# A change to a kernel

A Trainium2 kernel in Tile for eight cores. Each change is traced through the code before it is run; then its result is given, and at the end why.

## The inputs

From the reference program:

~~~python
D_MODEL = 1024
BATCH = 1
SEQ = 1024
DEPTH = 2
N_MIXERS = 2
D_TOK = 3 * D_MODEL // 4
D_MEM = D_MODEL - D_TOK
HG_EXPAND = 128
HG_HEADS = D_TOK // HG_EXPAND
HG_VDIM = D_TOK // HG_HEADS
HG_CHUNK = 64
GM_CHUNK = 128
GM_GROUPS = 6
GM_GDIM = D_TOK // GM_GROUPS
MEM_LEN = 256
MEM_HEADS = 4
MEM_HDIM = D_MEM // MEM_HEADS
D_FF = -(-8 * D_MODEL // (3 * 256)) * 256
N_A = (DEPTH + 1) // 2
N_B = DEPTH // 2
EPS = 1e-6
kernel_name = "hybrid_hgrn2_gmlp_memxattn"
_first_inputs = setup_float32
_narrow_inputs = setup_float32
~~~

The reference program's inputs, by name, type and shape, before any split over the cores:

~~~text
x: bfloat16 [1, 1024, 1024]
mem: bfloat16 [1, 256, 1024]
mix_norm: bfloat16 [2, 1024]
mem_norm: bfloat16 [2, 1024]
w_mem_kv: bfloat16 [2, 1024, 512]
w_out: bfloat16 [2, 1024, 1024]
hg_w_in: bfloat16 [1, 1024, 3328]
hg_lb: bfloat16 [3, 768]
hg_onorm: bfloat16 [1, 768]
gm_w_in: bfloat16 [1, 1024, 1792]
gm_ln_g: bfloat16 [1, 768]
gm_ln_b: bfloat16 [1, 768]
gm_ws: bfloat16 [1, 6, 128, 128]
gm_bs: bfloat16 [1, 6, 128]
ffn_norm: bfloat16 [2, 1024]
w_ffn_in: bfloat16 [2, 1024, 5632]
w_ffn_out: bfloat16 [2, 2816, 1024]
final_norm: bfloat16 [1024]
~~~

## The kernel

This version passes the check below.

~~~python
import numpy as np
import concourse.bass as bass
import concourse.tile as tile
from concourse import mybir
from concourse.replica_groups import get_cc_xor_peer_info
from concourse.libnrt import logical_to_physical_core_id, PhysicalAddress, get_dma_mask_from_physical
BF = mybir.dt.bfloat16
F32 = mybir.dt.float32
H16 = mybir.dt.float16
U16 = mybir.dt.uint16
ACTF = mybir.ActivationFunctionType
ALU = mybir.AluOpType
AX = mybir.AxisListType
P = 128
D = 1024
KO = 8
NB = 2
T = 256
HPC = 3
DT = 384
FF = 2816
FH = 1408
NFT = 11
EPS = 1e-6
CHUNKS = [(0, 3), (3, 3), (6, 3), (9, 2)]
def input_shard_spec():
    return {
        "x": (None, ("core_a", "core_b"), None),
        "w_ffn_out": (None, "hbm", None),
    }
def _tables():
    tab = np.zeros((8, 20), np.float32)
    for r in range(8):
        j = r // 2
        for i in range(4):
            for m in range(4):
                tab[r, i * 4 + m] = 1.0 if i < m < j else 0.0
            tab[r, 16 + i] = 0.0 if i < j else -1.0e4
    cst = np.zeros((P, 128 + 32), np.float32)
    cst[:, 0:128] = np.eye(P)
    return tab, cst
def _peer(arm, rank):
    base = arm.logical - arm.logical % 8
    phys = logical_to_physical_core_id(base + rank, arm.node_id_4)
    pa = PhysicalAddress.from_phys(phys, node_id=arm.node_id_4)
    return dict(pid=pa.pnc, routing_id=pa.rid, dma_engine_mask=get_dma_mask_from_physical(arm.pa.phys, phys))
def kernel(tc, ins, outs):
    nc = tc.nc
    PSUM = bass.MemoryType.PSUM
    pools = [
        tc.tile_pool(name="cst", bufs=1),
        tc.tile_pool(name="wts", bufs=1),
        tc.tile_pool(name="act", bufs=1),
        tc.tile_pool(name="wrk", bufs=2),
        tc.tile_pool(name="ps", bufs=1, space=PSUM),
    ]
    from contextlib import ExitStack
    with ExitStack() as es:
        cst, wts, act, wrk, ps = [es.enter_context(p) for p in pools]
        _body(tc, nc, ins, outs, cst, wts, act, wrk, ps)
def _body(tc, nc, ins, outs, cst, wts, act, wrk, ps):
    V, S, PE, G, SY = nc.vector, nc.scalar, nc.tensor, nc.gpsimd, nc.sync
    tab_np, _ = _tables()
    tab = nc.inline_tensor(tab_np, name="grp_tab")
    STW = 3 * 128 + 6
    st_s = act.tile([P, STW], BF, name="st_s")
    st_r = act.tile([P, 4, STW], BF, name="st_r")
    px = [act.tile([P, D], BF, name=f"px{b}") for b in range(NB)]
    rx = [[act.tile([P, D], BF, name=f"rx{e}{b}") for b in range(NB)] for e in range(2)]
    rx = rx + rx
    ls_s = [act.tile([P, 2], F32, name=f"ls_s{b}") for b in range(NB)]
    ls_r = [act.tile([P, 2], F32, name=f"ls_r{b}") for b in range(NB)]
    gat = [act.tile([P, 3, D], BF, name=f"gat{b}") for b in range(NB)]
    ones = cst.tile([P, 256], BF, name="ones")
    V.memset(ones[:], 1.0)
    ident32 = cst.tile([P, P], F32, name="ident32")
    V.memset(ident32[:], 0.0)
    tri = cst.tile([P, P], F32, name="tri")
    V.memset(tri[:], 1.0)
    rows = cst.tile([48, P], BF, name="rows")
    for n_, name in enumerate(("mix_norm", "ffn_norm", "mem_norm")):
        G.dma_start(out=rows[16 * n_:16 * n_ + 16, :], in_=ins[name][:, :].rearrange("l (k p) -> (l k) p", p=P))
    G.affine_select(out=ident32[:], in_=ident32[:], compare_op=ALU.not_equal, fill=1.0, base=0,
                    pattern=[[-1, P]], channel_multiplier=1)
    G.affine_select(out=tri[:], in_=tri[:], compare_op=ALU.is_ge, fill=0.0, base=0,
                    pattern=[[1, P]], channel_multiplier=-1)
    mhalf = cst.tile([P, 4], F32, name="mhalf")
    V.memset(mhalf[:], -0.5)
    gv = [gat[b][:].rearrange("p a b -> p (a b)").bitcast(F32) for b in range(NB)]
    V.memset(gv[0], 0.0)
    ident = cst.tile([P, P], BF, name="ident")
    ident16 = cst.tile([P, P], H16, name="ident16")
    V.tensor_copy(ident[:], ident32[:])
    V.tensor_copy(ident16[:], ident32[:])
    G.memset(st_r[:].rearrange("p a b -> p (a b)").bitcast(F32), 0.0)
    V.memset(gv[1][:, 0:840], 0.0)
    G.memset(gv[1][:, 840:1536], 0.0)
    shared = [st_r[:], ls_r[0][:], ls_r[1][:], gat[0][:], gat[1][:]] + [rx[e][b][:] for e in range(2) for b in range(NB)]
    with tc.collective(replica_groups=[list(range(8))], shared_outs=shared, sems=31) as cc:
        ET = mybir.EngineType
        with tc.manual_schedule(engines={ET.PE, ET.Activation, ET.DVE, ET.Pool, ET.SP}):
            _main(tc, nc, ins, outs, cst, wts, act, wrk, ps, cc, tab,
                  st_s, st_r, px, rx, ls_s, ls_r, gat, ident32, tri, ones, rows, ident, ident16, mhalf)
def _main(tc, nc, ins, outs, cst, wts, act, wrk, ps, cc, tab, st_s, st_r, px, rx, ls_s, ls_r, gat, ident32, tri, ones, rows, ident, ident16, mhalf):
    V, S, PE, G, SY = nc.vector, nc.scalar, nc.tensor, nc.gpsimd, nc.sync
    POOL = mybir.EngineType.Pool
    sem_st, sem_g = cc.sems[0], [[cc.sems[11], cc.sems[12]], [cc.sems[29], cc.sems[30]]]
    sem_ls = [cc.sems[1], cc.sems[2]]
    sem_x = [[[cc.sems[[3, 13, 21][p] + 2 * e + b] for p in range(3)] for b in range(NB)] for e in range(4)]
    def bank(tag, dt=F32, name=None):
        n = 512 if dt == F32 else 1024
        return ps.tile([P, n], dt, tag=tag, bufs={"mm": 3, "acc": 3, "tr": 1, "wu": 1}[tag], name=name or tag)
    xb = [act.tile([P, D], BF, tag=f"xf{b}", name=f"xb{b}") for b in range(NB)]
    SY.dma_start(out=xb[0][:], in_=ins["x"][0, 0:P, :])
    S.dma_start(out=xb[1][:], in_=ins["x"][0, P:2 * P, :])
    S.preload_act_table_set("natural_log_exp_and_others")
    pid = SY.snap(SY.partition_id())
    h = SY.snap(pid % 2)
    h384 = SY.snap(h * DT)
    h128 = SY.snap(h * P)
    h1408 = SY.snap(h * FH)
    w0 = ins["hg_w_in"][0]
    w1 = ins["gm_w_in"][0]
    dmas = []
    def wdma(out, in_):
        d = SY.dma_start(out=out, in_=in_)
        if len(dmas) >= 6:
            tc.add_manual_dep(d.ins, dmas[-6].ins.name,
                              mybir.DependencyInfo(mybir.DependencyClass.Sync, mybir.DependencyReason.DATA), reason="few in flight")
        dmas.append(d)
    def ko(ap):
        return ap.rearrange("(o p) n -> p o n", p=P)
    def slot(name):
        return wts.tile([P, KO * DT], BF, tag="wch", bufs=13, name=name)
    def cols_load(name, parts):
        t = slot(name)
        v = t[:].rearrange("p (o n) -> p o n", o=KO)
        for c, n, src in parts:
            m = 4 if n > P else 2
            for q in range(m):
                o = slice(q * KO // m, (q + 1) * KO // m)
                wdma(v[:, o, c:c + n], ko(src)[:, o, :])
        return v
    row4 = cst.tile([4, DT], BF, name="row4")
    SY.dma_start(out=row4[0:3, :], in_=ins["hg_lb"][:, bass.ds(h384, DT)])
    SY.dma_start(out=row4[3:4, :], in_=ins["hg_onorm"][0:1, bass.ds(h384, DT)])
    wf = cols_load("wf", [(0, DT, w0[:, bass.ds(h384 + 768, DT)])])
    memb = [act.tile([P, D], BF, tag="xbn", bufs=2, name=f"memb{b}") for b in range(2)]
    for b in range(2):
        SY.dma_start(out=memb[b][:], in_=ins["mem"][0, b * P:(b + 1) * P, :])
    wv = cols_load("wv", [(0, DT, w0[:, bass.ds(h384 + 1536, DT)])])
    wq = cols_load("wq", [(0, DT, w0[:, bass.ds(h384, DT)])])
    wm = []
    for l in range(2):
        qsrc = [(0, P, w0[:, bass.ds(h128 + 3072, P)])] if l == 0 else []
        wm.append(cols_load(f"wm{l}", qsrc + [(P, P, ins["w_mem_kv"][l][:, bass.ds(h128, P)]),
                                       (2 * P, P, ins["w_mem_kv"][l][:, bass.ds(h128 + 256, P)])]))
    wg = cols_load("wg", [(0, DT, w0[:, bass.ds(h384 + 2304, DT)])])
    tabt = cst.tile([P, 20], F32, name="tabt")
    SY.dma_start(out=tabt[:], in_=tab[bass.ds(pid, 1), :].broadcast_to([P, 20]))
    def load_wo(l):
        w = slot(f"wo{l}")
        v = w[:].rearrange("p (k n) -> p k n", k=3)
        m = wts.tile([P, D], BF, tag="wom", bufs=2, name=f"wom{l}")
        src = ins["w_out"][l, bass.ds(h384, DT), :].rearrange("(k p) n -> p k n", p=P)
        for k in range(3):
            wdma(v[:, k, :], src[:, k, :])
        wdma(m[:], ins["w_out"][l, bass.ds(h128 + 768, P), :])
        return lambda k, c: v[:, k, c] if k < 3 else m[:, c]
    def load_ffi(l):
        r = []
        for (c0, n) in CHUNKS:
            r.append([cols_load(f"ffi{l}{c0}{gu}", [(0, n * P, ins["w_ffn_in"][l][:, bass.ds(h1408 + (gu * FF + c0 * P), n * P)])])
                      for gu in range(2)])
        return r
    def load_ffo(l):
        r = []
        for (c0, n) in CHUNKS:
            v = slot(f"ffo{l}{c0}")[:].rearrange("p (k n) -> p k n", k=3)
            for k in range(n):
                wdma(v[:, k, :], ins["w_ffn_out"][l, (c0 + k) * P:(c0 + k + 1) * P, :])
            r.append(v)
        return r
    wo0 = load_wo(0)
    lng = cst.tile([P, 2, DT], BF, name="lng")
    SY.dma_start(out=lng[:, 0, :], in_=ins["gm_ln_g"][0:1, bass.ds(h384, DT)].broadcast_to([P, DT]))
    SY.dma_start(out=lng[:, 1, :], in_=ins["gm_ln_b"][0:1, bass.ds(h384, DT)].broadcast_to([P, DT]))
    h3 = SY.snap(h * 3)
    wsr = cst.tile([P, HPC, P], BF, name="wsr")
    SY.dma_start(out=wsr[:], in_=ins["gm_ws"][0, bass.ds(h3, 3), :, :].rearrange("g t s -> t g s"))
    bsr = cst.tile([1, DT], BF, name="bsr")
    SY.dma_start(out=bsr[:], in_=ins["gm_bs"][0:1, bass.ds(h3, 3), :].rearrange("o g t -> o (g t)"))
    gfin = cst.tile([P, D], BF, name="gfin")
    SY.dma_start(out=gfin[:], in_=ins["final_norm"][0:D].unsqueeze(0).broadcast_to([P, D]))
    ffi0 = load_ffi(0)
    ffo0 = load_ffo(0)
    wv1 = cols_load("wv1", [(0, DT, w1[:, bass.ds(h384 + 768, DT)])])
    wqm1 = wts.tile([P, KO, P], BF, tag="wom", bufs=2, name="wqm1")
    wdma(wqm1[:], ko(w1[:, bass.ds(h128 + 1536, P)]))
    wu1 = cols_load("wu1", [(0, DT, w1[:, bass.ds(h384, DT)])])
    wo1 = load_wo(1)
    ffi1 = load_ffi(1)
    ffo1 = load_ffo(1)
    def rsqrt(out, in_, eps, scale=1.0):
        t = wrk.tile([P, 4], F32, tag="rsq", bufs=4, name="rsq")
        n = in_.shape[-1]
        V.tensor_scalar(t[:, 0:n], in_, scale, eps, ALU.mult, ALU.add)
        G.tensor_tensor(out, t[:, 0:n], mhalf[:, 0:n], ALU.pow)
    def n_sq(xt):
        ss = wrk.tile([P, 1], F32, tag="ss", bufs=3, name="ss")
        junk = wrk.tile([P, D], BF, tag="junk", bufs=1, name="junk")
        S.activation(junk[:], xt, ACTF.Square, accum_out=ss[:])
        return ss
    def n_rs(ss):
        r = wrk.tile([P, 1], F32, tag="rstd", bufs=4, name="rstd")
        rsqrt(r[:], ss[:], EPS, 1.0 / D)
        return r
    def n_xn(xt, r, out=None):
        xn = out if out is not None else wrk.tile([P, D], H16, tag="xn", bufs=2, name="xn")[:]
        V.tensor_scalar(xn, xt, r[:], None, ALU.mult)
        return xn
    def t_half(xn, half, tag="mm"):
        pt = bank(tag)
        for k in range(4):
            kk = half * 4 + k
            PE.matmul(pt[:, k * P:(k + 1) * P], lhsT=xn[:, kk * P:(kk + 1) * P], rhs=ident16[:], start=True, stop=True)
        return pt
    def t_evac(pt, half, g, out):
        V.tensor_tensor(out[:, half * 4:half * 4 + 4, :], pt[:].rearrange("p (k t) -> p k t", k=4),
                        g[:, half * 4:half * 4 + 4].unsqueeze(2).to_broadcast([P, 4, P]), ALU.mult)
    def norm_T(xn, g, out):
        for half in range(2):
            t_evac(t_half(xn, half), half, g, out)
    def hT_tile(b, name):
        return act.tile([P, KO, P], H16, tag=f"hT{b}", name=name)
    def mm_k(out, w, c0, n, rhs):
        for k in range(KO):
            PE.matmul(out, lhsT=w[:, k, c0:c0 + n], rhs=rhs[:, k, :], start=(k == 0), stop=(k == KO - 1))
    def send_pair(dst, src, sem, wait=2200):
        for arm in tc.SwitchCoreId([POOL], n=128):
            cc.remote_dma(dst, src, remote_sem=sem, **_peer(arm, (arm.logical % 8) ^ 1))
        cc.wait_inc(sem, 16, acquire=[dst], expected_ns=wait)
    wbank = bank("wu")
    def warm(n):
        for _ in range(n):
            PE.matmul(wbank[:, 0:256], lhsT=ones[:, 0:P], rhs=ones[:, 0:256], start=True, stop=True)
    warm(22)
    ss = [n_sq(xb[b][:]) for b in range(NB)]
    rA = n_rs(ss[0])
    xnA = n_xn(xb[0][:], rA)
    rB = n_rs(ss[1])
    rps = bank("tr", BF)
    PE.transpose(rps[:, 0:48], rows[:], ident[0:48, 0:48])
    cols = cst.tile([P, 48], F32, name="cols")
    V.tensor_copy(cols[:], rps[:, 0:48])
    gmix = [cols[:, 0:8], cols[:, 8:16]]
    gffn = [cols[:, 16:24], cols[:, 24:32]]
    gmem = [cols[:, 32:40], cols[:, 40:48]]
    hT = [hT_tile(b, f"hT0{b}") for b in range(NB)]
    pts = [t_half(xnA, 0), t_half(xnA, 1)]
    t_evac(pts[0], 0, gmix[0], hT[0])
    xnB = n_xn(xb[1][:], rB)
    t_evac(pts[1], 1, gmix[0], hT[0])
    r4 = bank("tr", BF)
    for k in range(3):
        PE.transpose(r4[:, 4 * k:4 * k + 4], row4[:, k * P:(k + 1) * P], ident[0:4, 0:4])
    pts = [t_half(xnB, 0), t_half(xnB, 1)]
    c4 = cst.tile([P, 4, 3], F32, name="c4")
    V.tensor_copy(c4[:], r4[:, 0:12].rearrange("p (k d) -> p d k", d=4))
    hl = c4[:, 0:3, :]
    onrm = c4[:, 3, :]
    lbt = cst.tile([P, 6, 3], F32, name="lbt")
    mx = lbt[:, 0, :]
    V.tensor_tensor(mx, hl[:, 0, :], hl[:, 1, :], ALU.max)
    V.tensor_tensor(mx, mx, hl[:, 2, :], ALU.max)
    V.tensor_tensor(lbt[:, 1:4, :], hl, lbt[:, 0:1, :].to_broadcast([P, 3, 3]), ALU.subtract)
    S.activation(lbt[:, 1:4, :], lbt[:, 1:4, :], ACTF.Exp)
    S.preload_act_table_set("sigmoid_and_others")
    for half in range(2):
        t_evac(pts[half], half, gmix[0], hT[1])
    def proj_T(w, b):
        t = bank("acc")
        for i in range(HPC):
            mm_k(t[:, i * P:(i + 1) * P], w, i * P, P, hT[b])
        return t[:, 0:DT].rearrange("p (h t) -> p h t", h=HPC)
    mbig = cst.tile([P, 32], F32, name="mbig")
    mdia = cst.tile([P, 32], F32, name="mdia")
    s16 = cst.tile([P, 1], F32, name="s16")
    n16 = cst.tile([P, 1], F32, name="n16")
    mdu = cst.tile([P, 32], mybir.dt.int32, name="mdu")
    for b4 in range(4):
        G.tensor_copy(mdia[32 * b4:32 * b4 + 32, :], tri[32 * b4:32 * b4 + 32, 32 * b4:32 * b4 + 32])
    G.memset(mbig[:], 0.0)
    V.reduce_sum(s16[:], ident32[:].rearrange("p (a b c) -> p a b c", a=4, b=2)[:, :, 0, :], axis=AX.XY)
    V.tensor_scalar(n16[:], s16[:], -1.0, 1.0, ALU.mult, ALU.add)
    G.tensor_copy(mbig[:, 16:32], s16[:].to_broadcast([P, 16]))
    G.tensor_scalar(mdia[:, 16:32], mdia[:, 16:32], n16[:], None, ALU.mult)
    V.tensor_copy(mdu[:], mdia[:])
    scT = act.tile([P, NB, HPC, P], BF, name="scT")
    G.memset(scT[:].rearrange("p b h t -> p (b h t)").bitcast(F32), 0.0)
    kM = [act.tile([P, 2, 256], H16, name=f"kM{l}") for l in range(2)]
    for l in range(2):
        G.memset(kM[l][:].rearrange("p a b -> p (a b)").bitcast(F32), 0.0)
    def n_sq_v(xt):
        ss = wrk.tile([P, 1], F32, tag="ss", bufs=3, name="ssv")
        junk = wrk.tile([P, D], BF, tag="junk", bufs=1, name="junk")
        V.tensor_tensor_reduce(junk[:], xt, xt, 1.0, 0.0, ALU.mult, ALU.add, ss[:])
        return ss
    sg = act.tile([P, D], F32, tag="xr0", name="sg")[:, 0:768].rearrange("p (h t) -> p h t", h=HPC)
    fps = [proj_T(wf, b) for b in range(NB)]
    S.activation(sg[:, :, 0:P], fps[0], ACTF.Sigmoid)
    ss1 = n_sq(memb[1][:])
    S.activation(sg[:, :, P:2 * P], fps[1], ACTF.Sigmoid)
    S.preload_act_table_set("natural_log_exp_and_others")
    ssm = [n_sq_v(memb[0][:])]
    V.tensor_tensor(lbt[:, 4, :], lbt[:, 1, :], lbt[:, 2, :], ALU.add)
    V.tensor_tensor(lbt[:, 4, :], lbt[:, 4, :], lbt[:, 3, :], ALU.add)
    V.reciprocal(lbt[:, 4, :], lbt[:, 4, :])
    lb = cst.tile([P, 3, 3], F32, name="lb")
    V.tensor_tensor(lbt[:, 5, :], lbt[:, 1, :], lbt[:, 4, :], ALU.mult)
    V.tensor_scalar(lb[:, 0, :], lbt[:, 5, :], 1e-18, None, ALU.max)
    V.tensor_scalar(lb[:, 1, :], lbt[:, 5, :], -1.0, None, ALU.add)
    V.tensor_scalar(lb[:, 2, :], lbt[:, 5, :], -1.0, 1.0, ALU.mult, ALU.add)
    def mem_T_mm(k):
        pt = bank("mm")
        for u in range(2):
            for b in range(2):
                PE.matmul(pt[:, u * 256 + b * P:u * 256 + (b + 1) * P], lhsT=xm[b][:, (k + u) * P:(k + u + 1) * P], rhs=ident16[:], start=True, stop=True)
        return pt
    def mem_T_evac(l, mT, k, pt):
        for u in range(2):
            if l and u:
                V.tensor_scalar(mT[:, k + u, :], pt[:, u * 256:u * 256 + 256], gmem[l][:, k + u:k + u + 1], None, ALU.mult)
                continue
            S.activation(mT[:, k + u, :], pt[:, u * 256:u * 256 + 256], ACTF.Copy, scale=gmem[l][:, k + u:k + u + 1])
    mT0 = act.tile([P, KO, 256], H16, tag="m1", name="mT0")
    lf = [act.tile([P, DT], F32, tag=f"vg{i}", name=f"lf{i}")[:, 0:T] for i in range(2)]
    lf.append(wrk.tile([P, DT], F32, tag="sq", bufs=2, name="lf2")[:, 0:T])
    kT = act.tile([P, HPC, T], BF, tag="kT", name="kT")
    bb = act.tile([P, D], F32, tag="xr1", name="bb")[:, 0:768].rearrange("p (h t) -> p h t", h=HPC)
    for i in range(HPC):
        S.activation(lf[i], sg[:, i, :], ACTF.Ln, scale=lb[:, 2, i:i + 1], bias=lb[:, 0, i:i + 1])
        G.tensor_scalar(kT[:, i, :], sg[:, i, :], -1.0, lb[:, 1, i:i + 1], ALU.add, ALU.mult)
    ssm.append(ss1)
    rm = [n_rs(ssm[b]) for b in range(2)]
    xmt = act.tile([P, 2, D], H16, tag="m0", name="xm")
    xm = [xmt[:, b, :] for b in range(2)]
    vt = act.tile([P, NB, DT], BF, name="vt")
    def tok_proj(out, w, hTb):
        for k in range(KO):
            PE.matmul(out, lhsT=hTb[:, k, :], rhs=w[:, k, :], start=(k == 0), stop=(k == KO - 1))
    pvs = [bank("acc"), bank("acc")]
    for b in range(NB):
        tok_proj(pvs[b][:, 0:DT], wv, hT[b])
    qT = act.tile([P, HPC, T], BF, name="qT")
    pqs = [proj_T(wq, b) for b in range(2)]
    ek = act.tile([P, HPC, T], BF, tag="x32", name="ek")
    kst = act.tile([P, HPC, T], BF, tag="x16", name="kst")
    def e_kst(i):
        V.tensor_tensor(kst[:, i, :], ek[:, i, :], kT[:, i, :], ALU.mult)
    kps = [bank("mm", BF), bank("tr", BF)]
    ktk = act.tile([P, HPC, NB, P], BF, tag="kb", name="ktk")
    def state_T(i):
        t, o = kps[i // 2], (i % 2) * 256
        for b in range(NB):
            PE.transpose(t[:, o + b * P:o + (b + 1) * P], kst[:, i, b * P:(b + 1) * P], ident[:])
    for i in range(HPC):
        for b in range(NB):
            c = slice(b * P, (b + 1) * P)
            V.tensor_tensor_scan(bb[:, i, c], ones[:, 0:P], lf[i][:, c], 0.0, ALU.mult, ALU.add)
        b2 = bb[:, i, :].rearrange("p (n t) -> p n t", t=P)
        V.tensor_tensor(lf[i].rearrange("p (n t) -> p n t", t=P), b2[:, :, P - 1:P].to_broadcast([P, 2, P]), b2, ALU.subtract)
        if i < 2:
            S.activation(vt[:, i, :], pvs[i][:, 0:DT], ACTF.Copy)
        S.activation(ek[:, i, :], lf[i], ACTF.Exp)
        if i:
            e_kst(i - 1)
            state_T(i - 1)
        if i == 1:
            S.activation(qT[:, :, 0:P], pqs[0], ACTF.Copy)
    dec = act.tile([P, HPC, NB], F32, name="dec")
    blast = bb[:].rearrange("p h (b t) -> p h b t", b=NB)[:, :, :, P - 1]
    ltot = act.tile([P, HPC], F32, name="ltot")
    V.tensor_scalar(xm[0], memb[0][:], rm[0][:], None, ALU.mult)
    e_kst(2)
    S.activation(dec[:], blast, ACTF.Exp)
    S.activation(qT[:, :, P:2 * P], pqs[1], ACTF.Copy)
    V.tensor_copy(ktk[:, 0:2].rearrange("p h b k -> p (h b k)"), kps[0][:, 0:512])
    state_T(2)
    def blk(t, b, u):
        return t[:, :, b * P:(b + 1) * P].rearrange("p h (n two u) -> p h n two u", two=2, u=u)
    def blk1(t, u):
        return t[:, :, :].rearrange("p h (n two u) -> p h n two u", two=2, u=u)
    def lvl_sub(hh, b):
        n = 64 // hh
        d = wrk.tile([P, HPC, P], F32, tag="dd", bufs=6, name=f"d{hh}")
        bv, dv = blk(bb, b, hh), blk1(d, hh)
        ref = bv[:, :, :, 0, hh - 1:hh].to_broadcast([P, HPC, n, hh])
        G.tensor_tensor(dv[:, :, :, 0, :], ref, bv[:, :, :, 0, :], ALU.subtract)
        G.tensor_tensor(dv[:, :, :, 1, :], bv[:, :, :, 1, :], ref, ALU.subtract)
        return d
    def mid_sub(b):
        d = wrk.tile([P, HPC, P], F32, tag="dd", bufs=6, name="db")
        b48 = bb[:, :, b * P:(b + 1) * P].rearrange("p h (n t) -> p h n t", t=16)
        G.tensor_tensor(d[:].rearrange("p h (n t) -> p h n t", t=16), b48, b48[:, :, :, 7:8].to_broadcast([P, HPC, 8, 16]), ALU.subtract)
        return d
    def lvl_exp(d, scale=1.0, e=None):
        e = wrk.tile([P, HPC, P], BF, tag="ee", bufs=4, name="e") if e is None else e
        S.activation(e[:], d, ACTF.Exp, scale=scale)
        return e
    xs = {hh: act.tile([P, HPC, T], BF, tag=f"x{hh}", name=f"x{hh}") for hh in (64, 32)}
    def lvl_mul(hh, b, e):
        ev, ov, kv, qv_ = blk1(e, hh), blk(xs[hh], b, hh), blk(kT, b, hh), blk(qT, b, hh)
        V.tensor_tensor(ov[:, :, :, 0, :], ev[:, :, :, 0, :], kv[:, :, :, 0, :], ALU.mult)
        V.tensor_tensor(ov[:, :, :, 1, :], ev[:, :, :, 1, :], qv_[:, :, :, 1, :], ALU.mult)
    d64 = lvl_sub(64, 0)
    V.tensor_copy(ktk[:, 2].rearrange("p b k -> p (b k)"), kps[1][:, 0:256])
    V.tensor_tensor(ltot[:], blast[:, :, 0], blast[:, :, 1], ALU.add)
    V.tensor_copy(st_s[:, 384:387], ltot[:])
    V.tensor_tensor(st_s[:, 387:390], ltot[:], st_s[:, 384:387], ALU.subtract)
    SA = act.tile([P, HPC, P], BF, name="SA")
    Sps = [bank("acc") for _ in range(3)]
    def state_mm(i, b):
        o = Sps[b][:, i * P:(i + 1) * P] if i < 2 else Sps[2][:, b * P:(b + 1) * P]
        PE.matmul(o, lhsT=ktk[:, i, b, :], rhs=vt[:, b, i * P:(i + 1) * P], start=True, stop=True)
        return o
    so = {(i, b): state_mm(i, b) for b in range(NB) for i in range(2)}
    for b in range(NB):
        so[2, b] = state_mm(2, b)
    pq = bank("tr")
    mm_k(pq[:, 0:P], wm[0], 0, P, hT[0])
    mm_k(pq[:, P:2 * P], wm[0], 0, P, hT[1])
    e64 = lvl_exp(d64[:])
    S.activation(SA[:, 0:2, :], Sps[0][:, 0:256].rearrange("p (h v) -> p h v", h=2), ACTF.Copy)
    S.activation(SA[:, 2, :], Sps[2][:, 0:P], ACTF.Copy)
    for i in range(HPC):
        V.scalar_tensor_tensor(st_s[:, i * P:(i + 1) * P], SA[:, i, :], dec[:, i, 1:2], so[i, 1], ALU.mult, ALU.add)
    V.tensor_scalar(xm[1], memb[1][:], rm[1][:], None, ALU.mult)
    d32 = lvl_sub(32, 0)
    db = mid_sub(0)
    d16 = lvl_sub(16, 0)
    for arm in tc.SwitchCoreId([POOL], n=128):
        r = arm.logical % 8
        for xr_ in (2, 4, 6):
            cc.remote_dma(st_r[:, r // 2, :], st_s[:], remote_sem=sem_st, **_peer(arm, r ^ xr_))
        tot = sum(bin(_peer(arm, r ^ xr_)["dma_engine_mask"]).count("1") for xr_ in (2, 4, 6))
        assert tot == 32, tot
    cc.wait_inc(sem_st, 32, acquire=[st_r[:]])
    pms = {k: mem_T_mm(k) for k in (0, 2)}
    e32 = lvl_exp(d32[:])
    V.tensor_scalar(db[:], db[:], 80.0, -80.0, ALU.min, ALU.max)
    lvl_mul(64, 0, e64)
    e1 = lvl_exp(db[:])
    e16 = lvl_exp(d16[:])
    lvl_mul(32, 0, e32)
    mem_T_evac(0, mT0, 0, pms[0])
    e2 = lvl_exp(db[:], -1.0)
    xs[16] = act.tile([P, HPC, T], BF, tag="x16", name="x16")
    lvl_mul(16, 0, e16)
    mem_T_evac(0, mT0, 2, pms[2])
    pms[4] = mem_T_mm(4)
    pms[6] = mem_T_mm(6)
    qb = act.tile([P, HPC, T], BF, tag="vg0", name="qb")
    kb = act.tile([P, HPC, T], BF, tag="kb", name="kb")
    qst = act.tile([P, HPC, T], BF, tag="vg1", name="qst")
    bs = [slice(b * P, (b + 1) * P) for b in range(NB)]
    V.tensor_tensor(qb[:, :, bs[0]], e1[:], qT[:, :, bs[0]], ALU.mult)
    V.tensor_tensor(kb[:, :, bs[0]], e2[:], kT[:, :, bs[0]], ALU.mult)
    mem_T_evac(0, mT0, 4, pms[4])
    eq = lvl_exp(bb[:, :, bs[0]])
    qm0 = act.tile([P, T], H16, name="qm0")
    S.activation(qm0[:], pq[:, 0:256], ACTF.Copy)
    mem_T_evac(0, mT0, 6, pms[6])
    d64 = lvl_sub(64, 1)
    d32 = lvl_sub(32, 1)
    db1 = mid_sub(1)
    V.tensor_tensor(qst[:, :, bs[0]], eq[:], qT[:, :, bs[0]], ALU.mult)
    e64 = lvl_exp(d64[:])
    d16 = lvl_sub(16, 1)
    e32 = lvl_exp(d32[:])
    V.tensor_scalar(db1[:], db1[:], 80.0, -80.0, ALU.min, ALU.max)
    eB = []
    for u in range(2):
        t = act.tile([P, D], BF, tag="xbn", bufs=2, name=f"eB{u}")
        eB += [t[:, v * DT:(v + 1) * DT].rearrange("p (h t) -> p h t", h=HPC) for v in range(2)]
    vM = []
    def mem_kv_mm(l, mT):
        pk = bank("mm")
        mm_k(pk[:, 0:256], wm[l], P, P, mT)
        for mt in range(2):
            for k in range(KO):
                PE.matmul(pk[:, 256 + mt * P:256 + (mt + 1) * P], lhsT=mT[:, k, mt * P:(mt + 1) * P], rhs=wm[l][:, k, 256:384],
                          start=(k == 0), stop=(k == KO - 1))
        kk = kM[l]
        vv = act.tile([P, 2, P], H16, name=f"vM{l}")
        for hh in range(2):
            S.activation(kk[64 * hh:64 * hh + 64, hh, :], pk[64 * hh:64 * hh + 64, 0:256], ACTF.Copy)
        S.activation(vv[:], pk[:, 256:512].rearrange("p (a d) -> p a d", a=2), ACTF.Copy)
        vM.append(vv)
    ldt = act.tile([P, 4, HPC], F32, name="ldt")
    wl = act.tile([P, 2, 3, HPC], F32, name="wl")
    tmp = wrk.tile([P, 3, HPC, 4], F32, tag="wltmp", bufs=1, name="wltmp")
    def weights():
        V.tensor_tensor(ldt[:], st_r[:, :, 384:387], st_r[:, :, 387:390], ALU.add)
        V.tensor_tensor(tmp[:], ldt[:].rearrange("p m h -> p h m").unsqueeze(1).to_broadcast([P, 3, 3, 4]),
                        tabt[:, 0:12].rearrange("p (i m) -> p i m", i=3).unsqueeze(2).to_broadcast([P, 3, 3, 4]), ALU.mult)
        V.tensor_reduce(wl[:, 0], tmp[:], axis=AX.X, op=ALU.add)
        V.tensor_tensor(wl[:, 0], wl[:, 0], tabt[:, 16:19].unsqueeze(2).to_broadcast([P, 3, 3]), ALU.add)
        S.activation(wl[:, 0], wl[:, 0], ACTF.Exp)
        V.tensor_tensor(wl[:, 1], wl[:, 0], dec[:, :, 0].unsqueeze(1).to_broadcast([P, 3, 3]), ALU.mult)
    sw = act.tile([P, NB, 3, HPC, P], BF, name="sw")
    def weigh(b):
        for eng, s0, s1 in (((V, 0, 1), (G, 1, 3)) if b == 0 else ((G, 0, 3),)):
            eng.tensor_tensor(sw[:, b, s0:s1], st_r[:, s0:s1, 0:DT].rearrange("p s (h v) -> p s h v", h=HPC),
                              wl[:, b, s0:s1].unsqueeze(3).to_broadcast([P, s1 - s0, HPC, P]), ALU.mult)
    def scores_mm(b):
        x64, x32, x16 = xs[64], xs[32], xs[16]
        pa = bank("mm" if b else "acc")
        pbc = bank("mm")
        t0 = b * P
        for i in range(HPC):
            c = i * P
            PE.matmul(pa[0:64, c + 64:c + 128], lhsT=x64[:, i, t0:t0 + 64], rhs=x64[:, i, t0 + 64:t0 + 128], start=True, stop=True)
        for i in range(HPC):
            c = i * P
            for u in range(2):
                o = 64 * u
                PE.matmul(pa[o:o + 32, c + o + 32:c + o + 64], lhsT=x32[:, i, t0 + o:t0 + o + 32],
                          rhs=x32[:, i, t0 + o + 32:t0 + o + 64], start=True, stop=True)
        for i in range(HPC):
            for u in range(4):
                o = 32 * u
                PE.matmul(pbc[o:o + 32, i * 32:i * 32 + 32], lhsT=x16[:, i, t0 + o:t0 + o + 32],
                          rhs=x16[:, i, t0 + o:t0 + o + 32], start=True, stop=True, tile_position=(0, o))
        for i in range(HPC):
            for u in range(4):
                o = 32 * u
                PE.matmul(pbc[o:o + 32, 128 + i * 32:128 + i * 32 + 32], lhsT=kb[:, i, t0 + o:t0 + o + 32],
                          rhs=qb[:, i, t0 + o:t0 + o + 32], start=True, stop=True, tile_position=(0, o))
        return pa, pbc
    def scores_evac(b, pa, pbc):
        pa3 = pa[:, 0:384].rearrange("p (h t) -> p h t", h=3)
        dd = wrk.tile([P, HPC, 32], F32, tag="dcomp", bufs=2, name="dcomp")
        V.tensor_tensor(dd[:], pbc[:, 0:96].rearrange("p (h t) -> p h t", h=3), mbig[:].unsqueeze(1).to_broadcast([P, 3, 32]), ALU.mult)
        V.copy_predicated(dd[:], mdu[:].unsqueeze(1).to_broadcast([P, 3, 32]), pbc[:, 128:224].rearrange("p (h t) -> p h t", h=3))
        for u in range(4):
            o = 32 * u
            if u % 2:
                S.activation(scT[o:o + 32, b, :, o:o + 32], dd[o:o + 32, :, :], ACTF.Copy)
            else:
                G.tensor_copy(scT[o:o + 32, b, :, o:o + 32], dd[o:o + 32, :, :])
        S.activation(scT[0:64, b, :, 64:128], pa3[0:64, :, 64:128], ACTF.Copy)
        V.tensor_copy(scT[0:32, b, :, 32:64], pa3[0:32, :, 32:64])
        V.tensor_copy(scT[64:96, b, :, 96:128], pa3[64:96, :, 96:128])
    def attn_mm(l, qmb):
        pscore = bank("acc" if l else "mm")
        PE.matmul(pscore[:], lhsT=qmb, rhs=kM[l][:].rearrange("p h m -> p (h m)"), start=True, stop=True)
        return pscore[:].rearrange("p (h m) -> p h m", h=2)
    def attn_max(s3):
        nm = wrk.tile([P, 4], F32, tag="nm", bufs=2, name="nm")
        V.tensor_reduce(nm[:, 0:2], s3, axis=AX.X, op=ALU.max)
        V.tensor_scalar(nm[:, 0:2], nm[:, 0:2], -0.125, None, ALU.mult)
        return nm
    def attn_exp(s3, nm):
        pr = wrk.tile([P, 2, 256], H16, tag="pr", bufs=2, name="pr")
        for hh in range(2):
            S.activation(pr[:, hh, :], s3[:, hh, :], ACTF.Exp, scale=0.125, bias=nm[:, hh:hh + 1], accum_out=nm[:, 2 + hh:3 + hh])
        return pr
    def attn_div(nm, pr):
        V.reciprocal(nm[:, 2:4], nm[:, 2:4])
        for hh in range(2):
            V.tensor_scalar(pr[:, hh, :], pr[:, hh, :], nm[:, 2 + hh:3 + hh], None, ALU.mult)
    def attn_T(pr):
        pT = bank("tr", H16)
        for hh in range(2):
            for mt in range(2):
                PE.transpose(pT[:, (hh * 2 + mt) * P:(hh * 2 + mt + 1) * P], pr[:, hh, mt * P:(mt + 1) * P], ident16[:])
        prT = wrk.tile([P, 4, P], H16, tag="prT", bufs=2, name="prT")
        V.tensor_copy(prT[:].rearrange("p a t -> p (a t)"), pT[:, 0:512])
        return prT
    def attn_o(l, prT, out):
        po = bank("mm")
        for hh in range(2):
            for mt in range(2):
                PE.matmul(po[64 * hh:64 * hh + 64, 0:P], lhsT=vM[l][:, mt, 64 * hh:64 * hh + 64], rhs=prT[:, hh * 2 + mt, :],
                          start=(mt == 0), stop=(mt == 1))
        S.activation(out, po[:, 0:P], ACTF.Copy)
    hd = [act.tile([P, 4, P], BF, tag=f"hd{b}", name=f"hd0{b}") for b in range(NB)]
    gts = [act.tile([P, DT], BF, tag=f"uT{b}", name=f"gate{b}") for b in range(NB)]
    def g_proj(b):
        pg = bank("acc")
        tok_proj(pg[:, 0:DT], wg, hT[b])
        return pg
    def g_silu(b, pg):
        S.activation(gts[b][:], pg[:, 0:DT], ACTF.Silu)
    def hg_mm(b):
        po = bank("acc")
        for i in range(HPC):
            o = po[:, i * P:(i + 1) * P]
            c = slice(i * P, (i + 1) * P)
            PE.matmul(o, lhsT=scT[:, b, i, :], rhs=vt[:, b, c], start=True, stop=False)
            if b:
                PE.matmul(o, lhsT=qst[:, i, P:2 * P], rhs=SA[:, i, :], start=False, stop=False)
            for s_ in range(3):
                PE.matmul(o, lhsT=qst[:, i, b * P:(b + 1) * P], rhs=sw[:, b, s_, i, :], start=False, stop=(s_ == 2))
        return po
    def hg_norm(b, po):
        sq = wrk.tile([P, DT], F32, tag="sq", bufs=2, name="sq")
        S.activation(sq[:], po[:, 0:DT], ACTF.Square)
        ss = wrk.tile([P, 3], F32, tag="ss3", bufs=2, name="ss3")
        V.tensor_reduce(ss[:], sq[:].rearrange("p (h v) -> p h v", h=3), axis=AX.X, op=ALU.add)
        r3 = wrk.tile([P, 3], F32, tag="r3", bufs=2, name="r3")
        rsqrt(r3[:], ss[:], EPS, 1.0 / P)
        return r3
    def hg_gate(b, po, r3):
        og = wrk.tile([P, DT], BF, tag="og", bufs=2, name="og")
        for i in range(HPC):
            c = slice(i * P, (i + 1) * P)
            V.scalar_tensor_tensor(og[:, c], po[:, c], r3[:, i:i + 1], gts[b][:, c], ALU.mult, ALU.mult)
        return og
    def hg_outT(b, og):
        pT = bank("tr", BF)
        for i in range(HPC):
            PE.transpose(pT[:, i * P:(i + 1) * P], og[:, i * P:(i + 1) * P], ident[:])
        V.tensor_tensor(hd[b][:, 0:3, :], pT[:, 0:384].rearrange("p (h t) -> p h t", h=3),
                        onrm.unsqueeze(2).to_broadcast([P, 3, P]), ALU.mult)
    pa0, pbc0 = scores_mm(0)
    weights()
    weigh(0)
    e16 = lvl_exp(d16[:], e=eB[0])
    scores_evac(0, pa0, pbc0)
    e1 = lvl_exp(db1[:], e=eB[1])
    mem_kv_mm(0, mT0)
    e2 = lvl_exp(db1[:], -1.0, e=eB[2])
    po0 = hg_mm(0)
    eq = lvl_exp(bb[:, :, bs[1]], e=eB[3])
    sA = attn_mm(0, qm0[:, 0:P])
    sB = attn_mm(0, qm0[:, P:2 * P])
    pg0 = g_proj(0)
    pg1 = g_proj(1)
    lvl_mul(64, 1, e64)
    lvl_mul(32, 1, e32)
    r30 = hg_norm(0, po0)
    nmA = attn_max(sA)
    prA = attn_exp(sA, nmA)
    nmB = attn_max(sB)
    prB = attn_exp(sB, nmB)
    S.preload_act_table_set("silu_and_others")
    lvl_mul(16, 1, e16)
    V.tensor_tensor(qb[:, :, bs[1]], e1, qT[:, :, bs[1]], ALU.mult)
    V.tensor_tensor(kb[:, :, bs[1]], e2, kT[:, :, bs[1]], ALU.mult)
    attn_div(nmA, prA)
    prT = attn_T(prA)
    weigh(1)
    g_silu(0, pg0)
    g_silu(1, pg1)
    warm(3)
    attn_o(0, prT, hd[0][:, 3, :])
    pa1, pbc1 = scores_mm(1)
    V.tensor_tensor(qst[:, :, bs[1]], eq, qT[:, :, bs[1]], ALU.mult)
    og0 = hg_gate(0, po0, r30)
    warm(3)
    hg_outT(0, og0)
    warm(4)
    attn_div(nmB, prB)
    scores_evac(1, pa1, pbc1)
    xr = [act.tile([P, D], F32, tag=f"xr{b}", name=f"xr{b}") for b in range(NB)]
    HS = [slice(0, 512), slice(512, 768), slice(768, 1024)]
    XS = [slice(0, 512), slice(512, 1024)]
    def reduce_pair(e, b, mms, res_in):
        for p, sl_ in enumerate(HS):
            acc = bank("acc")
            a_ = acc[:, 0:sl_.stop - sl_.start]
            mms(a_, p)
            S.activation(px[b][:, sl_], a_, ACTF.Copy)
            V.tensor_tensor(xr[b][:, sl_], res_in[:, sl_], a_, ALU.add)
            send_pair(rx[e][b][:, sl_], px[b][:, sl_], sem_x[e][b][p])
    def out_proj(e, b, w, hdb, res):
        def mms(acc, p):
            for k in range(4):
                PE.matmul(acc, lhsT=hdb[:, k, :], rhs=w(k, HS[p]),
                          start=(k == 0), stop=(k == 3))
        reduce_pair(e, b, mms, res)
    hTn, ab = {}, {}
    def sq_half(xt, half, ss):
        junk = wrk.tile([P, D], BF, tag="junk", bufs=1, name="junk")
        S.activation(junk[:, HS[half]], xt[:, HS[half]], ACTF.Square, accum_out=ss[:, half:half + 1])
    def rs_halves(ss):
        t = wrk.tile([P, 4], F32, tag="rsq", bufs=4, name="rsq")
        r = wrk.tile([P, 1], F32, tag="rstd", bufs=4, name="rstd")
        V.tensor_scalar(t[:, 0:1], ss[:, 0:1], 1.0 / D, EPS, ALU.mult, ALU.add)
        V.tensor_scalar(t[:, 1:2], ss[:, 1:2], 1.0 / D, t[:, 0:1], ALU.mult, ALU.add)
        V.tensor_scalar(t[:, 2:3], ss[:, 2:3], 1.0 / D, t[:, 1:2], ALU.mult, ALU.add)
        G.tensor_tensor(r[:], t[:, 2:3], mhalf[:, 0:1], ALU.pow)
        return r
    def ab1(e, b, half):
        if half == 0:
            ab[b] = (act.tile([P, D], BF, tag="xbn", bufs=2, name=f"xn{e}{b}"), wrk.tile([P, 3], F32, tag="ss2", bufs=3, name="ss2"), e)
        t, ss, _ = ab[b]
        V.tensor_tensor(t[:, HS[half]], xr[b][:, HS[half]], rx[e][b][:, HS[half]], ALU.add)
        sq_half(t, half, ss)
    def ab2(b):
        t, ss, e = ab[b]
        ab[b] = (t, rs_halves(ss))
        G.tensor_tensor(xr[b][:], xr[b][:], rx[e][b][:], ALU.add)
    def ab3(b):
        t, r = ab[b]
        xn = wrk.tile([P, D], H16, tag="xn", bufs=2, name="xn")
        for sl_ in XS:
            V.tensor_scalar(xn[:, sl_], t[:, sl_], r[:], None, ALU.mult)
        ab[b] = xn[:]
    def ab4(b, g, tag="acc"):
        hTn[b] = hT_tile(b, "hn")
        p0, p1 = t_half(ab[b], 0, tag), t_half(ab[b], 1, tag)
        t_evac(p0, 0, g, hTn[b])
        for k in range(4, 8):
            S.activation(hTn[b][:, k, :], p1[:, (k - 4) * P:(k - 3) * P], ACTF.Copy, scale=g[:, k:k + 1])
    def hooks(e, b, g, ks=(0, 1, 2, 4)):
        return {("i", ks[0]): [lambda: ab1(e, b, 0), lambda: ab1(e, b, 1)], ("i", ks[1]): [lambda: ab1(e, b, 2), lambda: ab2(b)],
                ("i", ks[2]): [lambda: ab3(b)], ("i", ks[3]): [lambda: ab4(b, g)]}
    def ffn_in(l, b, hTb, ffi, hk={}, tanh=False):
        aT = act.tile([P, 16, P], BF, tag=f"m{b}", name=f"aT{l}{b}")
        tiles = [(ci, c0, j) for ci, (c0, n) in enumerate(CHUNKS) for j in range(n)]
        pts = {}
        def evac(p):
            n = min(2, NFT - 2 * p)
            pt = pts[p]
            gate, up = pt[:, 0:n * P], pt[:, 256:256 + n * P]
            aTv = aT[:, 2 * p:2 * p + n, :].rearrange("p u t -> p (u t)")
            sgt = wrk.tile([P, 256], F32, tag="sgt", bufs=2, name="sgt")
            if tanh:
                S.activation(sgt[:, 0:n * P], gate, ACTF.Tanh, scale=0.5)
                V.scalar_tensor_tensor(sgt[:, 0:n * P], sgt[:, 0:n * P], 1.0, gate, ALU.add, ALU.mult)
                V.scalar_tensor_tensor(aTv, sgt[:, 0:n * P], 0.5, up, ALU.mult, ALU.mult)
            else:
                S.activation(sgt[:, 0:n * P], gate, ACTF.Silu)
                V.tensor_tensor(aTv, sgt[:, 0:n * P], up, ALU.mult)
        early = (2,) if tanh else ()
        for c, (ci, c0, j) in enumerate(tiles):
            p, u = c // 2, c % 2
            if u == 0:
                pts[p] = bank("mm")
            for gu in range(2):
                mm_k(pts[p][:, gu * 256 + u * P:gu * 256 + (u + 1) * P], ffi[ci][gu], j * P, P, hTb)
            last = u == 1 or c == NFT - 1
            if last and p in early:
                evac(p)
            for f in hk.get(("i", c), ()):
                f()
            if last and p not in early:
                evac(p)
        return aT
    def ffn_out(l, e, b, aT, ffo, hk={}):
        for f in hk.get(("o", 0, -1), ()):
            f()
        def mms(acc, p):
            for ci, (c0, n) in enumerate(CHUNKS):
                for j in range(n):
                    c = c0 + j
                    PE.matmul(acc, lhsT=aT[:, c, :], rhs=ffo[ci][:, j, HS[p]],
                              start=(c == 0), stop=(c == NFT - 1))
                    for f in hk.get(("o", p, c), ()):
                        f()
        reduce_pair(e, b, mms, xr[b])
    out_proj(0, 0, wo0, hd[0], xb[0])
    prT = attn_T(prB)
    po1 = hg_mm(1)
    r31 = hg_norm(1, po1)
    attn_o(0, prT, hd[1][:, 3, :])
    mT1 = act.tile([P, KO, 256], H16, tag="m1", name="mT1")
    for k in range(0, KO, 2):
        mem_T_evac(1, mT1, k, mem_T_mm(k))
    ab1(0, 0, 0)
    ab1(0, 0, 1)
    ab1(0, 0, 2)
    og1 = hg_gate(1, po1, r31)
    mem_kv_mm(1, mT1)
    ab2(0)
    hg_outT(1, og1)
    ab3(0)
    wsp = bank("tr", BF)
    for g in range(HPC):
        PE.transpose(wsp[:, g * P:(g + 1) * P], wsr[:, g, :], ident[:])
    wsT = cst.tile([P, HPC, P], BF, name="wsT")
    warm(6)
    ab4(0, gffn[0])
    out_proj(0, 1, wo0, hd[1], xb[1])
    V.tensor_tensor(wsT[:], wsp[:, 0:384].rearrange("p (g t) -> p g t", g=3), tri[:].unsqueeze(1).to_broadcast([P, 3, P]), ALU.mult)
    hd1 = [act.tile([P, 4, P], BF, tag=f"hd{b}", name=f"hd1{b}") for b in range(NB)]
    vg, uT, qm1, pvv, puu, at = {}, {}, {}, {}, {}, {}
    def mix_v_mm(b):
        pv = bank("acc")
        tok_proj(pv[:, 0:DT], wv1, hTn[b])
        pvv[b] = pv
    def mix_v(b):
        pv = pvv[b]
        vg[b] = act.tile([P, DT], F32, tag=f"vg{b}", name=f"vg{b}")
        S.activation(vg[b][:], pv[:, 0:DT], ACTF.Gelu)
        st6 = wrk.tile([P, 6], F32, tag="st6", bufs=2, name="st6")
        V.bn_stats(st6[:], vg[b][:])
        V.bn_aggr(ls_s[b][:], st6[:])
        send_pair(ls_r[b][:], ls_s[b][:], sem_ls[b], None)
    def mix_q(b):
        pq_ = bank("tr")
        mm_k(pq_[:, 0:P], wqm1, 0, P, hTn[b])
        qm1[b] = act.tile([P, P], H16, name=f"qm1{b}")
        V.tensor_copy(qm1[b][:], pq_[:, 0:P])
    def mix_u_mm(b):
        pu = bank("acc")
        for i in range(HPC):
            mm_k(pu[:, i * P:(i + 1) * P], wu1, i * P, P, hTn[b])
        puu[b] = pu
    def mix_u(b):
        pu = puu[b]
        uT[b] = act.tile([P, HPC, P], BF, tag=f"uT{b}", name=f"uT{b}")
        S.activation(uT[b][:], pu[:, 0:384].rearrange("p (h t) -> p h t", h=3), ACTF.Gelu)
    def mix_ln1(b):
        sm = wrk.tile([P, 4], F32, tag="sm", bufs=2, name="sm")
        V.tensor_tensor(sm[:, 0:2], ls_s[b][:], ls_r[b][:], ALU.add)
        V.tensor_tensor(sm[:, 2:3], ls_s[b][:, 0:1], ls_r[b][:, 0:1], ALU.subtract)
        V.tensor_scalar(sm[:, 0:2], sm[:, 0:2], 0.5, None, ALU.mult)
        V.tensor_tensor(sm[:, 3:4], sm[:, 2:3], sm[:, 2:3], ALU.mult)
        V.scalar_tensor_tensor(sm[:, 1:2], sm[:, 3:4], 0.25, sm[:, 1:2], ALU.mult, ALU.add)
        rsqrt(sm[:, 3:4], sm[:, 1:2], EPS)
        vc = wrk.tile([P, DT], F32, tag="sq", bufs=2, name="vc")
        V.scalar_tensor_tensor(vc[:], vg[b][:], sm[:, 0:1], lng[:, 0, :], ALU.subtract, ALU.mult)
        return sm, vc
    def mix_ln2(b, sm, vc):
        vn = wrk.tile([P, DT], BF, tag="og", bufs=2, name="vn")
        V.scalar_tensor_tensor(vn[:], vc[:], sm[:, 3:4], lng[:, 1, :], ALU.mult, ALU.add)
        return vn
    def mix_sp(b, vn):
        psv = bank("mm")
        for g in range(HPC):
            o = psv[:, g * P:(g + 1) * P]
            PE.matmul(o, lhsT=vn[:, g * P:(g + 1) * P], rhs=wsT[:, g, :], start=True, stop=False)
            PE.matmul(o, lhsT=ones[0:1, 0:P], rhs=bsr[:, g * P:(g + 1) * P], start=False, stop=True)
        V.tensor_tensor(hd1[b][:, 0:3, :], uT[b][:], psv[:, 0:384].rearrange("p (g t) -> p g t", g=3), ALU.mult)
    def at_max(b):
        at[b] = [at[b], attn_max(at[b])]
    def at_exp(b):
        at[b] = [at[b][1], attn_exp(*at[b])]
    def at_T(b):
        at[b] = attn_T(at[b][1])
    def table(name):
        return lambda: S.preload_act_table_set(name)
    def m1_in(b):
        mix_v_mm(b)
        mix_v(b)
        mix_q(b)
        mix_u_mm(b)
        mix_u(b)
        S.preload_act_table_set("exp_and_others")
        at[b] = attn_mm(1, qm1[b][:])
    def m1_ln1(b):
        vn[b] = mix_ln1(b)
    def m1_ln2(b):
        vn[b] = mix_ln2(b, *vn[b])
    def m1_ao(b):
        attn_o(1, at[b], hd1[b][:, 3, :])
        mix_sp(b, vn[b])
    def m1_hooks(b, g):
        return {
            ("i", 5): [do(m1_in, b)],
            ("i", 6): [do(at_max, b), do(at_exp, b)],
            ("i", 7): [do(m1_ln1, b), lambda: attn_div(*at[b]), do(m1_ln2, b)],
            ("i", 8): [do(at_T, b)],
            ("i", 9): [do(m1_ao, b)],
            ("o", 0, -1): [do(out_proj, 2, b, wo1, hd1[b], xr[b])],
            ("o", 0, 9): [do(ab1, 2, b, 0)],
            ("o", 1, 2): [do(ab1, 2, b, 1)],
            ("o", 1, 4): [do(ab1, 2, b, 2), do(ab2, b), do(ab3, b)],
            ("o", 2, 6): [do(ab4, b, g, "mm")],
        }
    vn = {}
    def merge(*ds):
        r = {}
        for d in ds:
            for k, v in d.items():
                r.setdefault(k, []).extend(v)
        return r
    def do(f, *a):
        return lambda: f(*a)
    aT = ffn_in(0, 0, hTn[0], ffi0, hooks(0, 1, gffn[0], (3, 5, 6, 9)))
    S.preload_act_table_set("gelu_and_others")
    ffn_out(0, 1, 0, aT, ffo0)
    hk = merge(hooks(1, 0, gmix[1]), m1_hooks(0, gffn[1]))
    aT = ffn_in(0, 1, hTn[1], ffi0, hk, True)
    ffn_out(0, 1, 1, aT, ffo0, hk)
    S.preload_act_table_set("gelu_and_others")
    hk = merge(hooks(1, 1, gmix[1]), m1_hooks(1, gffn[1]))
    aT = ffn_in(1, 0, hTn[0], ffi1, hk, True)
    ffn_out(1, 3, 0, aT, ffo1, hk)
    S.preload_act_table_set("silu_and_others")
    fins = {}
    def fin1(b, half):
        if half == 0:
            fins[b] = wrk.tile([P, 3], F32, tag="ss2", bufs=3, name="ssf")
        V.tensor_tensor(xr[b][:, HS[half]], xr[b][:, HS[half]], rx[3][b][:, HS[half]], ALU.add)
        sq_half(xr[b], half, fins[b])
    def fin2(b):
        rs = rs_halves(fins[b])
        fin = act.tile([P, D], BF, tag=f"xf{b}", name=f"fin{b}")
        for half, sl_ in enumerate(XS):
            V.scalar_tensor_tensor(fin[:, sl_], xr[b][:, sl_], rs[:], gfin[:, sl_], ALU.mult, ALU.mult)
            for arm in tc.SwitchCoreId([POOL], n=128):
                r = arm.logical % 8
                if r >= 2 and r % 2 == b:
                    cc.remote_dma(gat[b][:, r // 2 - 1, sl_], fin[:, sl_], remote_sem=sem_g[b][half], **_peer(arm, 0))
                elif r == 0:
                    base = arm.logical
                    tot = 0
                    for q in range(2 + b, 8, 2):
                        sp = logical_to_physical_core_id(base + q, arm.node_id_4)
                        tot += bin(get_dma_mask_from_physical(sp, arm.pa.phys)).count("1")
                    cc.wait_inc(sem_g[b][half], tot, acquire=[gat[b][:, :, sl_]])
        o = outs[0][0].rearrange("(j b p) n -> b p j n", b=2, p=P)[b]
        SY.dma_start(out=o[:, 0, :], in_=fin[:])
        for half, sl_ in enumerate(XS):
            (SY if half else S).dma_start(out=o[:, 1:4, sl_], in_=gat[b][:, :, sl_])
    aT = ffn_in(1, 1, hTn[1], ffi1, {("i", 0): [do(fin1, 0, 0), do(fin1, 0, 1)], ("i", 2): [do(fin1, 0, 2)], ("i", 4): [do(fin2, 0)]})
    ffn_out(1, 3, 1, aT, ffo1, {("o", 1, 10): [do(fin1, 1, 0)], ("o", 2, 10): [do(fin1, 1, 1)]})
    fin1(1, 2)
    fin2(1)
~~~

## The check

Each version is built for the chip and then run in the instruction-level simulator with its race detector on. The run must end, and the outputs must be finite and agree with the reference within bounds. A version can fail by a data race, a semaphore race, a deadlock, NaN or inf, wrong values, a read of memory that it has not written, or a refusal by the build. The simulator fills memory that was never written with NaN and refuses most reads of bytes that still belong to an earlier tile. Tile gives a tile its slot at its first write; tiles of one tag take their slots in the order in which the code first writes them, while other ready work may be reordered; a deadlock over slots is found when the kernel is built. The race detector takes semaphore waits and drains, with what follows from them, as order. Queue order serves between TensorE's matmuls and transposes, except in the row-tile case below; on another engine it does not order a compute instruction's write after an earlier compute instruction's read, whatever the distance. It also counts as data races, when nothing orders them, two engines on one PSUM bank and 32-partition quadrant, reads included; two matmuls from different row tiles of one tiling mode into one bank and quadrant; and two Pool instructions in which different Q7 cores both read or both write the same 16 partitions, the cores being counted from each operand's start partition. A wait on an engine's compute instruction covers its earlier compute instructions. Most reads of SBUF or PSUM bytes last written under another tensor's name are refused, padding included.

## Change 1, to the kernel above

~~~diff
--- before.py
+++ after.py
@@ -674,7 +674,12 @@
             mms(a_, p)
             S.activation(px[b][:, sl_], a_, ACTF.Copy)
             V.tensor_tensor(xr[b][:, sl_], res_in[:, sl_], a_, ALU.add)
-            send_pair(rx[e][b][:, sl_], px[b][:, sl_], sem_x[e][b][p])
+        for arm in tc.SwitchCoreId([POOL], n=128):
+            to = _peer(arm, (arm.logical % 8) ^ 1)
+            for p, sl_ in enumerate(HS):
+                cc.remote_dma(rx[e][b][:, sl_], px[b][:, sl_], remote_sem=sem_x[e][b][p], **to)
+        for p, sl_ in enumerate(HS):
+            cc.wait_inc(sem_x[e][b][p], 16, acquire=[rx[e][b][:, sl_]], expected_ns=2200)
     def out_proj(e, b, w, hdb, res):
         def mms(acc, p):
             for k in range(4):
~~~

### Trace

1. The single hunk is in `reduce_pair`. It takes `send_pair(rx[e][b][:, sl_], px[b][:, sl_], sem_x[e][b][p])` out of the `HS` loop. After the loop it puts one `SwitchCoreId` with three `cc.remote_dma`, then three `cc.wait_inc(sem_x[e][b][p], 16, acquire=[rx[e][b][:, sl_]], ...)`. Touched are `rx`, `px`, nine-way `sem_x` entries and the order of Pool's instructions. No tag, shape or PSUM bank changes.

2. Operands of the new sends. `_peer(arm, (arm.logical % 8) ^ 1)` is the same dictionary that `send_pair` built. For p = 0, 1, 2 the slices are 0:512, 512:768 and 768:1024 on both `rx` and `px`. Each piece keeps its own semaphore: for e=0, b=0 these are `cc.sems` 3, 13 and 21. For e=3, b=1 they are 10, 20 and 28. Each receives one DMA and one wait for 16, so no increment can satisfy a different wait.

3. Do the sends have their sources? In code order `S.activation(px[b][:, sl_], a_, ACTF.Copy)` stands for all three pieces before the first send. Tracked dependencies cover the ScalarE write and the DMA read. The next write of `px[b]` is in a later `reduce_pair`, and the DMA reads still precede it in the trace.

4. Could the two cores wait on each other for ever? Each core issues all three sends before its first wait, and no send needs the peer's piece of the same exchange. The pair cannot block here.

5. Receive buffers are reused: `rx = rx + rx`, so e=2 lands in e=0's tiles and e=3 in e=1's. Does a later send hit a reader of the earlier exchange? In code order the new sends come no earlier than the old ones, each after all three `px` pieces. The change gives this old reuse more distance, not less.

6. The removed in-loop waits had a second role: any hook called by `mms` inside the loop could read a piece already received. Every reader of `rx` must be placed against the waits.
   - e=0: `ab1(0, 0, ...)` comes after `out_proj(0, 0, ...)` has returned; b=1 is read from hooks of a later `ffn_in`. Closed.
   - e=1: `hooks(1, 0, ...)` and `hooks(1, 1, ...)` run in the `ffn_in` after their `ffn_out`. Closed.
   - e=2: `("o", 0, -1)` runs `out_proj(2, b, ...)` to its end, waits included, before `mms` of the enclosing exchange. `ab1(2, b, 0)` follows at `("o", 0, 9)`. Closed.
   - e=3, b=0: `fin1(0, 0)` runs in the next `ffn_in`. Closed.
   - e=3, b=1: `ffn_out(1, 3, 1, aT, ffo1, {("o", 1, 10): [do(fin1, 1, 0)], ("o", 2, 10): [do(fin1, 1, 1)]})`. These hooks run inside the very loop whose waits moved.

7. Running that last call. At p=0, c goes 0 to 10, then `px[1][:, 0:512]` and `xr[1][:, 0:512]` are written; formerly the send and wait for piece 0 came next. At p=1, after c=10, `fin1(1, 0)` executes `V.tensor_tensor(xr[b][:, HS[half]], xr[b][:, HS[half]], rx[3][b][:, HS[half]], ALU.add)`, reading `rx[3][1][:, 0:512]`. At p=2, c=10, `fin1(1, 1)` reads columns 512:768. Only after the loop do the sends and acquiring waits appear. `fin1(1, 2)`, after the call, is properly behind its wait.

8. What do the two early reads see, and does anything order them? `rx[3][1]` is `rx[1][1]`, last acquired for e=1, so the bytes are initialised and hold the old exchange's sums. The peer's DMA for e=3 writes those same bytes. Its issue depends on the peer's own `px` pieces, not on this core's VectorE read. The local wait follows the read and says nothing about whether the peer wrote before or after. The Trainium skill's overview page says that engines are independent and synchronise only through semaphores; no semaphore here runs from this read to the peer's write.

9. Could an earlier exchange order it by implication? The peer's e=3 send can depend on this core's e=2 data, which predates the p=1 read. This core's own e=3 sends come after the read, but the peer waits on them only after issuing its own. The read and remote write stay unordered on every schedule.

10. Weighing: operands, semaphore counts and progress hold. The certain fault is the read of `rx[3][1]` against the peer's incoming DMA, in two pieces. The stale e=1 sums would also spoil the second token block's final output, but that shows only at comparison after the run. The race detector should report the unordered accesses first.

Verdict before the run: it fails with a data race (chance of passing: 4 in 100).

### Result

The version failed with a data race.

~~~text
concourse.bass_interp.WorkerRaceCondition: Worker process crashed during simulation: 1 (exit code 1), 4 (exit code 1), 6 (exit code 1), 7 (exit code 1), 8 (exit code 1)
Worker 1 raised bass_rust.RaceCondition: Multi-core race on rx11_116: prior op issued by core 1, current op issued by core 0 (detected on core 0)
READ(rx11_116) without proper synchronization with prior op WRITE(rx11_116) that updates collective_10_88 to 16, but this READ only waited on collective_10_88 >= 0.
Prior Instruction I-6156 :  PL RemoteDMAHostgenTriggerAnt wait:S[monotonic_255]>=R[Pool_monotonic_255_cnt] out=[dt.bfloat16@rx11_116_set:[[1024, 128], [1, 512]]] in=[dt.bfloat16@px1_112_set:[[1024, 128], [1, 512]]] local_sem_update=SyncUpdate(sync_type='semaphore', id=153, ant_name='DMAHOSTGEN1_88', update_mode='sem-add-imm', update_value=16, update_reg=None) dma_engine_masks=[65535] alu_ops=[0] n_srcs=[1] n_dsts=[1] dst_core_ids=[4] dst_routing_ids=[0] dst_write_sems=[111] dst_write_sem_names=['collective_10_88'] src_core_ids=[256] src_read_sems=[256] src_read_sem_names=['']  layer=timed_kern [cut]
Current Instruction I-6118 : DVE TensorTensor wait:S[DVE_88]>=275 out=[dt.float32@xr1_1397_set:[[1024, 128], [1, 512]]] in=[dt.float32@xr1_1397_set:[[1024, 128], [1, 512]], dt.bfloat16@rx11_116_set:[[1024, 128], [1, 512]]] op=AluOpType.add  update:S[DVE_88]++1 layer=timed_kernel
Prior Instruction Traceback:
File "kernel.py", line 60, in kernel
_body(tc, nc, ins, outs, cst, wts, act, wrk, ps)
File "kernel.py", line 102, in _body
_main(tc, nc, ins, outs, cst, wts, act, wrk, ps, cc, tab,
File "kernel.py", line 927, in _main
ffn_out(1, 3, 1, aT, ffo1, {("o", 1, 10): [do(fin1, 1, 0)], ("o", 2, 10): [do(fin1, 1, 1)]})
File "kernel.py", line 769, in ffn_out
reduce_pair(e, b, mms, xr[b])
File "kernel.py", line 680, in reduce_pair
cc.remote_dma(rx[e][b][:, sl_], px[b][:, 
~~~

## Trying a fix

Steps 6 to 8 found this. I-6118 is core 0's VectorE read of rx11_116, columns 0:512, in fin1(1, 0), waiting only for collective_10_88 >= 0; I-6156 is core 1's e=3 send, adding 16. The fin1(1, 1) hook needs the same move behind the new waits.

~~~diff
--- before.py
+++ after.py
@@ -925,5 +925,7 @@
             (SY if half else S).dma_start(out=o[:, 1:4, sl_], in_=gat[b][:, :, sl_])
     aT = ffn_in(1, 1, hTn[1], ffi1, {("i", 0): [do(fin1, 0, 0), do(fin1, 0, 1)], ("i", 2): [do(fin1, 0, 2)], ("i", 4): [do(fin2, 0)]})
-    ffn_out(1, 3, 1, aT, ffo1, {("o", 1, 10): [do(fin1, 1, 0)], ("o", 2, 10): [do(fin1, 1, 1)]})
+    ffn_out(1, 3, 1, aT, ffo1)
+    fin1(1, 0)
+    fin1(1, 1)
     fin1(1, 2)
     fin2(1)
~~~

Both reads now follow cc.wait_inc for sem_x[3][1][0] and sem_x[3][1][1], so each waits for 16, as fin1(1, 2) does. All sends stay grouped. Each count, slot and PSUM bank stays as it was, and the three Square sums still precede fin2(1). A second race hidden by the first stays possible, but the other readers already follow their exchanges and the reused rx tiles keep their old ordering chain. Chance of passing: 93 in 100.

The patched version passed the check.

The run confirms that, with both early reads moved, no further fault was hidden; the patched version was not run on a chip. The patch cures it and keeps the grouped sends. In code order the first two final adds and squares now come after the last piece's matmuls and sends, where they stood inside the loop before. No run tested the `fin1(1, 1)` move alone.

## Why change 1 failed

The rule is settled from the tools' source: `cc.wait_inc` holds no engine by default. This core's later accesses to the `acquire=` buffers wait for the count. In the passing kernel, `send_pair` inside the `HS` loop declared each piece before the next one began, which put both hooks behind their declarations.

On a chip this does harm (not run): the add no longer waits for the peer's piece 0, so it can take the sums left by e=1 in the same tile (`rx = rx + rx`), and the final output is then wrong.

The trace in hindsight. The forecast was right, by the real cause. Steps 6 to 8 decided it: step 6 found the two hooks inside the loop, step 7 placed them ahead of the waits, step 8 found nothing ordering the reads.

Step 1 is false in "nine-way `sem_x` entries": the comprehension makes 4·2·3 = 24, three per exchange. Step 2's numbers 10, 20 and 28 recount correctly. Steps 4 and 9 treat `cc.wait_inc` as a point at which a core waits; by default it holds no engine, and it is later accesses to the acquired buffers that wait. Their conclusions, that the pair cannot block here and that nothing orders the read, still stand.

The message shows only the piece-0 read; the piece-1 read follows from the code and is not shown by a run of its own. The stale sums of step 10 were not reached by the failing run.

To carry over. When a non-blocking `cc.wait_inc` is moved out of a loop, list every access inside that loop, those of its callbacks included, and check whether one reads or writes an acquired buffer before the place where the declaration now stands.
